# A change to a kernel

A Trainium2 kernel in Tile. Each change is traced through the code before it is run; then its result is given, and at the end why.

## The inputs

From the reference program:

~~~python
D_MODEL = 1024
BATCH = 1
SEQ = 512
DEPTH = 1
CTX_LEN = 256
GRID_W = 64
N_BRANCHES = 2
EPS = 1e-6
F32 = jnp.float32
DN_HEADS = 8
DN_DK = 128
DN_DV = 128
DN_CONV = 5
DN_CHUNK = 64
MLA_HEADS = 8
MLA_Q_RANK = 384
MLA_KV_RANK = 256
MLA_NOPE = 128
MLA_ROPE = 64
MLA_QK_DIM = MLA_NOPE + MLA_ROPE
MLA_V = 128
Q_BLOCK = 128
ROPE_BASE = 10000.0
N_EXPERTS = 16
EC_CAPACITY = 2
EXPERT_FF = 1408
DN_QKV_DIM = 2 * DN_HEADS * DN_DK + DN_HEADS * DN_DV
OFF_Z = DN_QKV_DIM
OFF_ALPHA = OFF_Z + DN_HEADS * DN_DV
OFF_BETA = OFF_ALPHA + 2 * DN_HEADS
OFF_CQ = OFF_BETA + 2 * DN_HEADS
OFF_CKV = OFF_CQ + MLA_Q_RANK
OFF_KROPE = OFF_CKV + MLA_KV_RANK
OFF_GATE = OFF_KROPE + MLA_ROPE
D_IN = OFF_GATE + N_BRANCHES * D_MODEL
IN_OFFSETS = (OFF_Z, OFF_ALPHA, OFF_BETA, OFF_CQ, OFF_CKV, OFF_KROPE, OFF_GATE)
kernel_name = "hybrid_deltanet_mla_ec_moe_dit_block"
_drawn_inputs = setup_inputs
def setup_inputs(seed: int = 0) -> dict:
    key = jax.random.key(seed)
    ks = jax.random.split(key, 26)
    d = D_MODEL
    nrm = lambda k, shape, scale: jax.random.normal(k, shape, F32) * scale
    gain = lambda k, n: 1.0 + 0.02 * jax.random.normal(k, (DEPTH, n), F32)
    dt = jnp.exp(jax.random.uniform(ks[10], (DEPTH, 2, DN_HEADS), F32, math.log(1e-3), math.log(1e-1)))
    return {
        'x': nrm(ks[0], (BATCH, SEQ, d), 1.0),
        'c': nrm(ks[1], (BATCH, d), 1.0),
        'ctx': nrm(ks[2], (BATCH, CTX_LEN, d), 1.0),
        'c_ctx': nrm(ks[3], (d,), 1.0),
        'ada_w': nrm(ks[4], (DEPTH, d, 6 * d), d ** -0.5),
        'ada_b': nrm(ks[5], (DEPTH, 6 * d), 0.02),
        'norm1_g': gain(ks[6], d),
        'norm2_g': gain(ks[7], d),
        'w_in': nrm(ks[8], (DEPTH, d, D_IN), d ** -0.5),
        'conv_w': nrm(ks[9], (DEPTH, DN_CONV, DN_QKV_DIM), DN_CONV ** -0.5),
        'a_log': jnp.log(jax.random.uniform(ks[11], (DEPTH, 2, DN_HEADS), F32, 1.0, 16.0)),
        'dt_bias': dt + jnp.log(-jnp.expm1(-dt)),
        'dn_norm_g': gain(ks[12], DN_DV),
        'w_out_a': nrm(ks[13], (DEPTH, DN_HEADS * DN_DV, d), (DN_HEADS * DN_DV) ** -0.5),
        'q_a_norm_g': gain(ks[14], MLA_Q_RANK),
        'w_uq': nrm(ks[15], (DEPTH, MLA_Q_RANK, MLA_HEADS * MLA_QK_DIM), MLA_Q_RANK ** -0.5),
        'kv_a_norm_g': gain(ks[16], MLA_KV_RANK),
        'w_ukv': nrm(ks[17], (DEPTH, MLA_KV_RANK, MLA_HEADS * (MLA_NOPE + MLA_V)), MLA_KV_RANK ** -0.5),
        'q_norm_g': gain(ks[18], MLA_QK_DIM),
        'k_norm_g': gain(ks[19], MLA_QK_DIM),
        'w_out_b': nrm(ks[20], (DEPTH, MLA_HEADS * MLA_V, d), (MLA_HEADS * MLA_V) ** -0.5),
        'w_o': nrm(ks[21], (DEPTH, d, d), d ** -0.5),
        'router_w': nrm(ks[22], (DEPTH, d, N_EXPERTS), d ** -0.5),
        'w_gate': nrm(ks[23], (DEPTH, N_EXPERTS, d, EXPERT_FF), d ** -0.5),
        'w_up': nrm(ks[24], (DEPTH, N_EXPERTS, d, EXPERT_FF), d ** -0.5),
        'w_down': nrm(ks[25], (DEPTH, N_EXPERTS, EXPERT_FF, d), EXPERT_FF ** -0.5),
    }
def setup_inputs(seed=0):
    import zlib
    import numpy as np
    out = dict(_drawn_inputs(seed))
    spreads = {}
    factors = {'norm1_g': 3.512,
     'norm2_g': 2.926,
     'dn_norm_g': 4.648,
     'q_a_norm_g': 8.0,
     'kv_a_norm_g': 8.0,
     'q_norm_g': 8.0,
     'k_norm_g': 8.0}
    for name, (base, spread) in spreads.items():
        noise = np.random.default_rng([zlib.crc32(name.encode()), seed]).standard_normal(out[name].shape)
        drawn = base * np.exp(spread * noise) if base else spread * noise
        out[name] = jnp.asarray(drawn.astype(out[name].dtype))
    for name, factor in factors.items():
        out[name] = (out[name] * factor).astype(out[name].dtype)
    return out
~~~

## The kernel

This version passes the check below. Parts that the changes do not touch are left out, as marked.

~~~python
import math
from contextlib import ExitStack
from itertools import chain
import numpy as np
import concourse.bass as bass
import concourse.tile as tile
from concourse import mybir
from concourse._compat import with_exitstack
F32 = mybir.dt.float32
F32R = mybir.dt.float32r
BF16 = mybir.dt.bfloat16
AF = mybir.ActivationFunctionType
OP = mybir.AluOpType
AX = mybir.AxisListType
PSUM = bass.MemoryType.PSUM
DRAM = bass.MemoryType.DRAM
P = 128
D = 1024
KT = 8
SEQ = 512
CTX = 256
TOK = SEQ + CTX
NH = 8
EPS = 1e-6
RANK_Q = 384
RANK_KV = 256
ROPE = 64
QKD = 192
NE = 16
CAP = 64
FF = 1408
C_Q, C_K, C_V, C_Z, C_AL, C_CQ, C_CKV, C_KR, C_GT = 0, 1024, 2048, 3072, 4096, 4128, 4512, 4768, 4832
PRM = dict(yh=2, ne=2, me=7, eb=5, xl=4, zr=3.5, ring=(3, 1, 2, 6, 7, 8, 0, 4, 5), d3=3, ma=1, s3=1, r3=1.5, p0=40, h0=41, jc=100, c1=5, c2=1, ql=7, ql2=1, xe='ddap', p2=1, pin=7, qb=1, sl=0, wb=2, da=3, rb=3, mf=0, wv=1, yl=14, ai=4, am=130, ph=112, pp=113, va=110, sc=120, ld=1.22, la=1.0, lm=1.44, cm=1.03, stop=0, seed=None, gc=(0, 0, 4, 16, 16), ch=3, hp=0, rk=20, rz=30, rc=40, rg=25, ra=45, aa=2, lat=1.0, zp=1, gpre=1, ahead=6, rgate=10)
STEP_F = [4, 5, 0, 1, 2, 3]
STEP_B = [5, 4, 3, 2, 1, 0]
_COLS = {}
# ... lines 37 to 39 left out
    parts = [
        ("ident", (p == f)),
        ("nh", np.full((P, 1), -0.5)),
        ("half", np.full((P, 1), 0.5)),
        ("ones", np.ones((P, P))),
        ("nsel16", -1.0 * (p % 32 == np.arange(NE)[None, :])),
# ... lines 46 to 69 left out
CONST = _const_array()
class _Job:
    def __init__(self, gen, after, lock):
        self.gen, self.after, self.need, self.guard = gen, list(after), lock, None
        self.done, self.ready, self.holds = False, 0.0, False
class _Emit:
    def __init__(self):
        self.jobs, self.clock, self.owner = [], 0.0, None
    def add(self, rank, gen, after=(), lock=False):
        j = _Job(gen, after, lock)
        j.rank = rank
        self.jobs.append(j)
        self.jobs.sort(key=lambda x: x.rank)
        return j
# ... lines 84 to 114 left out
    def until(self, *jobs):
        while any(not j.done for j in jobs):
            self.step()
def mm3(nc, out, wh, wl, xh, xl, first, last):
    nc.tensor.matmul(out, wh, xh, start=first, stop=False)
    nc.tensor.matmul(out, wh, xl, start=False, stop=False)
    nc.tensor.matmul(out, wl, xh, start=False, stop=last)
class _Pinned:
    def __init__(self, tc, engine):
        self._tc, self._e = tc, engine
    def __getattr__(self, name):
        f = getattr(self._e, name)
        return lambda *a, **kw: self._tc.keep_in_program_order(f(*a, **kw))
@with_exitstack
def hybrid_block(ctx: ExitStack, tc: tile.TileContext, I, out, dbg=None):
    nc = tc.nc
    dbg = dbg or {}
    def tap(name, ap):
        if name in dbg:
            nc.sync.dma_start(dbg[name], ap)
    def opened(**kw):
        cm = tc.tile_pool(bufs=1, **kw)
        return cm.__enter__(), lambda: cm.__exit__(None, None, None)
    def kept(**kw):
        return ctx.enter_context(tc.tile_pool(bufs=1, **kw))
    LATE = dict(reuse_waits="tile")
    NCST = _COLS["cos"][0]
    cp = kept(name="cp")
    ce, ce_close = opened(name="ce")
    sm_cm = tc.tile_pool(name="sm", bufs=2)
    sm = sm_cm.__enter__()
    dr = kept(name="dr", space=DRAM)
    st_cm = tc.tile_pool(name="st", bufs=2)
    st = st_cm.__enter__()
# ... lines 149 to 152 left out
    def pmm(shape, name):
        return ps.tile(shape, F32, tag="mm", name=name, bufs=2)
    flip = [0]
    def ptr(shape, name):
        flip[0] ^= 1
        return ps.tile(shape, F32, tag=f"t{flip[0]}", name=name)
    def pdn(shape, name):
        return psd.tile(shape, F32, tag="dn", name=name, bufs=4)
    CUT = [0, _COLS["half"][1], _COLS["iota"][1], NCST]
    csts = [pool.tile([P, b - a], F32, name=f"cst{i}") for i, (pool, a, b) in enumerate(zip((cp, cp, ce), CUT, CUT[1:]))]
    nc.sync.dma_start(csts[0], I["cst"][:, 0:CUT[1]])
    def K(n):
        a, b = _COLS[n]
        i = sum(a >= c for c in CUT[1:])
        return csts[i][:, a - CUT[i]:b - CUT[i]]
    ident = K("ident")
    ya_d = [dr.tile([2 * P, SEQ], F32, name=f"ya_d{p}") for p in range(4)]
    yb_d = [dr.tile([2 * P, SEQ], F32, name=f"yb_d{p}") for p in range(4)]
    ma_d = dr.tile([D, SEQ], F32, name="ma_d")
    cq_d = dr.tile([RANK_Q, SEQ], F32, name="cq_d")
    ckv_d = dr.tile([RANK_KV, TOK], F32, name="ckv_d")
    gt_d = dr.tile([2 * D, SEQ], F32, name="gt_d")
    mod_d = dr.tile([2, D], F32, name="mod_d")
    def rsqrt(out_ap, in_ap, scale):
        nc.gpsimd.tensor_scalar(out_ap, in_ap, scale, EPS, op0=OP.mult, op1=OP.add)
        nh = K("nh")
        for _ in range(len(out_ap.shape) - 2):
            nh = nh.unsqueeze(2)
        nc.gpsimd.tensor_tensor(out_ap, out_ap, nh.to_broadcast(list(out_ap.shape)), op=OP.pow)
    cl = ce.tile([P, KT, 32], F32, name="cl")
# ... lines 183 to 186 left out
    abw = gp.tile([P, KT, 96], F32, name="abw")
    alv = gp.tile([P, 2, 16], F32, name="alv")
    vw, vw_close = opened(name="vw")
    vr, vr_close = opened(name="vr")
    VR = vr.tile([P, 2, P], F32, name="VR")
    xn = []
    for t in range(6):
        xt = vw.tile([P, D], F32, name=f"xt{t}")
        src = I["x"][0, t * P:(t + 1) * P, :] if t < 4 else I["ctx"][0, (t - 4) * P:(t - 3) * P, :]
        nc.sync.dma_start(xt, src)
        xn.append(xt)
    row = 0
    VOFF = {}
# ... lines 200 to 210 left out
    ss0 = vr.tile([P, 6], F32, name="ss0")
    junk0 = st.tile([P, D], BF16, tag="whi", name="junk0")
    XT = vr.tile([P, KT, TOK], F32, name="XT")
    VT = cp.tile([P, row], F32, name="VT")
    CW = ce.tile([P, 120], F32, name="CW")
    V = lambda n: VT[:, VOFF[n][0]:VOFF[n][1]]
    CWv = CW.rearrange("p (t f) -> p t f", t=5)
    mods = {}
    def ada(q, raw_tile, banks, ahead):
        raws, pa = [], []
        def load(n):
            for k in range(len(raws), min(KT, n)):
                raw = raw_tile(f"aw{q}_{k}")
                nc.sync.dma_start(raw, I["ada_w"][0, k * P:(k + 1) * P, q * D:(q + 1) * D])
                raws.append(raw)
        for k0 in (0, 4):
# ... lines 227 to 241 left out
        r = cp.tile([P, KT, 2], F32, name=f"mod{q}")
        b0 = VOFF["ada_b"][0] + q * KT
        for k0 in (0, 4):
# ... lines 245 to 251 left out
        yield 0.9, 1, None if q in (2, 5) else "-"
        if q in (2, 5):
            pr = banks([KT, P], f"pr{q}")
            rc = ce.tile([P, KT], F32, name=f"rc{q}")
            nc.vector.tensor_copy(rc, r[:, :, 0])
            nc.tensor.transpose(pr, rc, ident)
            rr = ce.tile([KT, P], F32, name=f"rr{q}")
# ... lines 259 to 261 left out
    def load_split(src, kt, m, name, lo_eng=None, tiles=None):
        raw, wh, wl = tiles or (st.tile([P, kt, m], F32, tag="raw", name=f"raw_{name}", **RAW),
                                st.tile([P, kt, m], F32R, tag="whi", name=f"wh_{name}", **WB),
                                st.tile([P, kt, m], F32R, tag="wlo", name=f"wl_{name}", **WB))
        issued[name] = nc.sync.dma_start(raw, src).ins
        nc.scalar.activation(wh, raw, AF.Copy)
        (lo_eng or nc.gpsimd).tensor_sub(wl, raw, wh.bitcast(F32))
        return wh, wl
    em = _Emit()
    em.tc = tc
    NB = 4
    TE, SE, VE, GP = (_Pinned(tc, e) for e in (nc.tensor, nc.scalar, nc.vector, nc.gpsimd))
    HT = [hp.tile([P, 2, 2, 2, SEQ], F32R, tag=f"h{i}", name=f"ht{i}") for i in range(2)]
    HT = [HT[i // 2][:, i % 2] for i in range(NB)]
    HC = hq.tile([P, 3, 2, 2, CTX], F32R, tag="V", name="hc0")
    HC = [HC[:, i] for i in range(3)] + [hq.tile([P, 2, 2, CTX], F32R, tag="QN", name="hc1")]
    hx = lambda k, l: HT[k // 2][:, k % 2, l]
    hc = lambda k, l: HC[k // 2][:, k % 2, l]
    SEG = ((slice(0, 512), 0), (slice(512, TOK), 1))
    md = ce.tile([P, NB, 2, 2, 2], F32, name="md")
    gs1 = ce.tile([P, NB, 2, 2], F32, name="gs1")
    FIRST = (("k0", C_K), ("q0", C_Q), ("v0", C_V), ("k1", C_K + P))
    first = {}
    aq, raws = [], []
    def load_block(i):
        a = vr.tile([P, 2, KT, 2 * P], F32, tag="aq", name=f"aq{i}", bufs=3)
        for l in (1, 0):
            nc.sync.dma_start(a[:, l], I["ada_w"][0, :, l * D + i * 256:l * D + i * 256 + 256].rearrange("(k p) c -> p k c", p=P))
        aq.append(a)
    def load_first(j):
        nm, c0 = FIRST[j]
        raw = st.tile([P, KT, P], F32, tag="raw", name=f"raw_{nm}")
        nc.sync.dma_start(raw, w_in[:, :, c0:c0 + P])
        raws.append(raw)
    def split_first(j):
        nm, _ = FIRST[j]
        if j < 2:
            w = [st.tile([P, KT, P], F32R, tag=("whi", "wlo")[l], name=f"wf{j}{l}") for l in range(2)]
        else:
            w = [vw.tile([P, KT, P], F32R, tag=f"xt{2 * j - 2 + l}", name=f"wf{j}{l}") for l in range(2)]
        SE.activation(w[0], raws[j], AF.Copy)
        GP.tensor_sub(w[1], raws[j], w[0].bitcast(F32))
        first[nm] = (w, pdn([P, 512], f"pl_{nm}"))
    def vectors():
        pt = ptr([P, 2, P], "ptv")
        TE.transpose(pt[:, 0, :row], VR[:row, 0, :], ident[:row, :row])
        TE.transpose(pt[:, 1, :120], VR[:120, 1, :], ident[:120, :120])
        VE.tensor_copy(VT, pt[:, 0, :row])
        VE.tensor_copy(CW, pt[:, 1, :120])
        SE.activation(cl[:, :, 0:2].rearrange("p k m -> p m k"),
                      VT[:, 0:16].rearrange("p (m k) -> p m k", k=KT), AF.Silu)
    def norm(t):
        SE.activation(junk0, xn[t], AF.Square, accum_out=ss0[:, t:t + 1])
        rsqrt(ss0[:, t:t + 1], ss0[:, t:t + 1], 1.0 / D)
        VE.tensor_scalar(xn[t], xn[t], ss0[:, t:t + 1], None, op0=OP.mult)
    def tokens(k):
        pl = (pmm if k in (4, 5) else pdn)([P, 512], f"pl{k}")
        for t in range(4):
            TE.transpose(pl[:, t * P:(t + 1) * P], xn[t][:, k * P:(k + 1) * P], ident)
        if k < 4:
            VE.tensor_copy(XT[:, k, 0:512], pl)
        else:
            SE.activation(XT[:, k, 0:512], pl, AF.Copy)
    def tokens_ctx(k):
        pc = ptr([P, 256], f"pcx{k}")
        for t in range(2):
            TE.transpose(pc[:, t * P:(t + 1) * P], xn[4 + t][:, k * P:(k + 1) * P], ident)
        SE.activation(XT[:, k, 512:], pc, AF.Copy)
    def modulate(i):
        pa = pmm([P, 512], f"pa{i}")
        for l in (1, 0):
            for k0 in (0, 4):
                for g in range(4):
                    TE.matmul(pa[32 * g:32 * g + 32, l * 256:l * 256 + 256], cl[:, k0 + g, :],
                              aq[i][:, l, k0 + g], start=(k0 == 0), stop=(k0 == 4))
        m = vw.tile([P, 512], F32, tag="ms", name=f"ms{i}", bufs=2)
        SE.activation(m, pa, AF.Copy)
        yield
        pc = ptr([P, 4, P], f"pc{i}")
        for k in range(4):
            TE.transpose(pc[:, k], m[:, k * P:(k + 1) * P], ident)
        VE.tensor_reduce(md[:, i].rearrange("p l k j -> p (l k) j"),
                         pc.rearrange("p k (g j) -> p k j g", g=4)[:, :, 0:2], axis=AX.X, op=OP.add)
        b0 = VOFF["ada_b"][0]
        ab_ = VT[:, b0:b0 + 2 * KT].rearrange("p (l k) -> p l k", l=2)[:, :, 2 * i:2 * i + 2]
        VE.tensor_add(md[:, i], md[:, i], ab_.unsqueeze(3).to_broadcast([P, 2, 2, 2]))
        VE.scalar_tensor_tensor(gs1[:, i], md[:, i, 1], 1.0,
                                V("norm1_g")[:, 2 * i:2 * i + 2].unsqueeze(2).to_broadcast([P, 2, 2]),
                                op0=OP.add, op1=OP.mult)
        yield
        for sl, j in SEG:
            if j:
                yield
            for kk in range(2):
                k, h = 2 * i + kk, (HC if j else HT)[i][:, kk]
                if j == 0:
                    ys[kk] = vw.tile([P, TOK], F32, tag=f"xt{kk}", name=f"hm{k}")
                y = ys[kk]
                SE.activation(h[:, 0], XT[:, k, sl], AF.Identity, bias=md[:, i, 0, kk, j:j + 1],
                              scale=gs1[:, i, kk, j:j + 1])
                VE.tensor_scalar(y[:, sl], XT[:, k, sl], gs1[:, i, kk, j:j + 1], md[:, i, 0, kk, j:j + 1],
                                 op0=OP.mult, op1=OP.add)
                (GP if j else VE).tensor_sub(h[:, 1], y[:, sl], h[:, 0].bitcast(F32))
        yield
    ys = {}
    def begin(i, *names):
        for nm in names:
            w, pl = first[nm]
            for q, l in ((0, 0), (0, 1), (1, 0)):
                for k in (2 * i, 2 * i + 1):
                    TE.matmul(pl, w[q][:, k], hx(k, l), start=(k + q + l == 0), stop=(k == KT - 1 and q == 1))
    load_block(0)
    load_first(0)
    load_first(1)
    load_block(1)
    load_first(2)
    load_block(2)
    load_first(3)
    load_block(3)
    nc.sync.dma_start(abw[:, :, 0:32], w_in[:, :, C_AL:C_AL + 32])
    nc.sync.dma_start(abw[:, :, 32:96], w_in[:, :, C_KR:C_KR + 64])
    nc.sync.dma_start(alv[:, 0], I["a_log"].rearrange("o a b -> o (a b)").to_broadcast([P, 16]))
    nc.sync.dma_start(alv[:, 1], I["dt_bias"].rearrange("o a b -> o (a b)").to_broadcast([P, 16]))
    for i in (1, 2):
        nc.sync.dma_start(csts[i], I["cst"][:, CUT[i]:CUT[i + 1]])
    m = [modulate(i) for i in range(NB)]
    for t in range(4):
        norm(t)
    vectors()
    tokens(0)
    norm(4)
    tokens(1)
    norm(5)
    for k in range(2, KT):
        tokens(k)
    for k in range(2):
        tokens_ctx(k)
    next(m[0])
    split_first(0)
    next(m[0])
    next(m[0])
    split_first(1)
    split_first(2)
    next(m[1])
    next(m[1])
    begin(0, "k0", "q0")
    next(m[1])
    begin(0, "v0")
    begin(1, "k0", "q0", "v0")
    for k in range(2, KT):
        tokens_ctx(k)
    next(m[0])
    split_first(3)
    next(m[2])
    next(m[2])
    begin(0, "k1")
    next(m[2])
    next(m[1])
    begin(2, "k0", "q0")
    next(m[3])
    begin(2, "v0")
    next(m[3])
    begin(1, "k1")
    next(m[3])
    next(m[2])
    begin(2, "k1")
    begin(3, "k0", "q0", "v0", "k1")
    next(m[3])
    vr_close()
    abh = st.tile([P, KT, 96], F32R, tag="whi", name="abh")
    abl = st.tile([P, KT, 96], F32R, tag="wlo", name="abl")
# ... lines 433 to 441 left out
        pc = pmm([P, 256], f"pc_{name}") if ctx_ else None
# ... lines 443 to 455 left out
    ab = st.tile([P, 6, 96], F32, name="ab", bufs=1)
    beta = st.tile(G3, F32, name="beta", bufs=1)
    gg = st.tile(G3, F32, name="gg", bufs=1)
    eg = st.tile(G3, F32, name="eg", bufs=1)
    neg = st.tile(G3, F32, name="neg", bufs=1)
    aT = st.tile(G3, F32, name="aT", bufs=1)
    dss = st.tile(G3, F32, name="dss", bufs=1)
    def gates():
        pl, pc = yield from proj(0, 96, "ab", True, (abh, abl))
        abT = gp.tile([96, TOK], F32, name="abT")
# ... lines 466 to 474 left out
        xg = gp.tile(G3, F32, name="xg")
        e = gp.tile(G3, F32, name="e")
        u = gp.tile(G3, F32, name="u")
        lnu = gp.tile(G3, F32, name="lnu")
# ... lines 479 to 487 left out
        z0 = gp.tile(G3, F32, name="z0")
# ... lines 489 to 504 left out
        dsc = gp.tile(G3, F32, name="dsc")
# ... lines 506 to 519 left out
    junk = st.tile([P, QKD], BF16, name="junk", bufs=1)
    def conv(pl, pc, ft, y, name):
        n_ = TOK if pc is not None else SEQ
        x = cx.tile([P, TOK], F32, tag="cx", name=f"cx_{name}", bufs=3)
        w = lambda j: CWv[:, j, ft:ft + 1]
        segs = [(pl, 0, SEQ)] + ([(pc, SEQ, CTX)] if pc is not None else [])
        for src, o, n in segs:
            nc.scalar.activation(x[:, o:o + n], src, AF.Copy)
        for src, o, n in segs:
# ... lines 529 to 534 left out
    def to_tokens(y, nt, name):
        for t0 in range(0, nt, 4):
            n = min(4, nt - t0)
            p_ = ptr([P, 4, P], f"ptn_{name}{t0}")
            for t in range(n):
                nc.tensor.transpose(p_[:, t], y[:, (t0 + t) * P:(t0 + t + 1) * P], ident)
            yield p_, t0, n
    def power(out_ap, in_ap, which):
        c = K(which)
        for _ in range(len(out_ap.shape) - 2):
            c = c.unsqueeze(2)
        nc.gpsimd.tensor_tensor(out_ap, in_ap, c.to_broadcast(list(out_ap.shape)), op=OP.pow)
    QK, QV, Z = {}, {}, {}
    NK, SK, RQ = {}, {}, {}
    def pair_tiles(p):
        if p in QK:
            return
        pool = dp if p % 2 else dq
        QK[p] = pool.tile([P, 2, 2, TOK], F32, tag="qk", name=f"qk{p}")
        QV[p] = pool.tile([P, 2, SEQ + TOK], F32, tag="qv", name=f"qv{p}")
        NK[p] = sm.tile([P, 6, 2], F32, tag="nk", name=f"nk{p}")
        SK[p] = sm.tile([P, 6, 2], F32, tag="sk", name=f"sk{p}")
        RQ[p] = sm.tile([P, 4, 2], F32, tag="rq_", name=f"rq_{p}")
# ... lines 558 to 562 left out
        pl, pc = yield from proj(C_K + h * P, P, f"k{h}", True)
# ... lines 564 to 586 left out
    def head_v(h):
        p, a = divmod(h, 2)
        pair_tiles(p)
        y = cx.tile([P, TOK], F32, tag="cy", name=f"cy{h}", bufs=1)
        pl, pc = yield from proj(C_V + h * P, P, f"v{h}", True)
        conv(pl, pc, 16 + h, y, f"v{h}")
        yield 0, 8, "-"
        vt = QV[p][:, a, 512:].rearrange("p (t d) -> p t d", d=P)
        for p_, t0, m in to_tokens(y, 6, f"v{h}"):
            nc.vector.tensor_mul(vt[:, t0:t0 + m], p_[:, :m],
                                 SK[p][:, t0:t0 + m, a:a + 1].to_broadcast([P, m, P]))
        yield 0.7, 1, None
    def head_z(h):
        p, a = divmod(h, 2)
        Z[h] = dp.tile([P, SEQ], F32, tag="z", name=f"z{h}", bufs=2)
        pl, _ = yield from proj(C_Z + h * P, P, f"z{h}")
        nc.scalar.activation(Z[h], pl, AF.Silu)
        yield 0, 1, "-"
    def spill(c0, dst, i, nm, ctx_=False):
        pl, pc = yield from proj(c0 + i * P, P, f"{nm}{i}", ctx_)
        f = cx.tile([P, TOK], F32, tag="cx", name=f"f{nm}{i}", bufs=3) if ctx_ or not late else \
            late[0].tile([P, SEQ], F32, tag="f", name=f"f{nm}{i}", bufs=4)
        nc.scalar.activation(f[:, :SEQ], pl, AF.Copy)
        if ctx_:
            nc.scalar.activation(f[:, SEQ:], pc, AF.Copy)
        nc.sync.dma_start(dst[i * P:(i + 1) * P, :], f[:, :TOK if ctx_ else SEQ])
        yield 0, 1, "-"
    late, DN, held = [], {}, []
    def prepare(p):
        qk, qv = QK[p], QV[p]
        if p < 3:
            W = kv.tile([P, 24, P], F32, tag="V", name=f"W{p}")
            A = kv.tile([P, 16, P], F32, tag="A", name=f"A{p}")
            A = [A[:, 0:8], A[:, 8:16]]
        else:
            W = hq.tile([P, 24, P], F32, tag="V", name=f"W{p}")
            A = [hq.tile([P, 8, P], F32, tag="QN", name=f"A{p}0"),
                 late[0].tile([P, 8, P], F32, tag="A", name=f"A{p}1")]
# ... lines 625 to 628 left out
        ik = sm.tile([P, 6, 2], F32, tag="ik", name=f"ik{p}")
        bp = sm.tile([P, 6, 2, 2], F32, tag="bp", name=f"bp{p}")
        dsp = sm.tile([P, 6, 2], F32, tag="dsp", name=f"dsp{p}")
# ... lines 632 to 636 left out
        def decay(t):
            lat = t < 4
            GH = pdn([P, 4, P], f"GH{p}{t}")
# ... lines 640 to 644 left out
            Dm = kv.tile([P, 4, P], F32, tag="D", name=f"D{p}{t}", bufs=2)
# ... lines 646 to 654 left out
        def use(t, GH, Dm):
# ... lines 656 to 666 left out
            if lat:
                Dp = dp.tile([P, 2, P], F32, tag="Dp", name=f"Dp{p}{t}")
# ... lines 669 to 682 left out
    def inverse(p):
        W, A, bp, _ = DN[p]
        inv = dp.tile([P, 3, 32, 32], F32, tag="inv", name=f"inv{p}")
        E = kv.tile([P, 24, 64], F32, tag="E", name=f"E{p}")
# ... lines 687 to 694 left out
        for j in range(31):
            n = 31 - j
            tmp = dp.tile([P, 272], F32, tag="tmp", name=f"tmp{p}{j}", bufs=2)
# ... lines 698 to 703 left out
        VX = inv[:, 0].rearrange("p i m -> p (i m)").rearrange("p (m i) -> p m i", i=32)
        XR = inv[:, 1].rearrange("p i m -> p (i m)").rearrange("p (m i) -> p m i", i=32)
# ... lines 706 to 758 left out
        lo, hi = slice(0, 64), slice(64, 128)
        def first(m0):
            pY = pdn([P, 8, 64], f"pY2{p}{m0}")
            for m in range(m0, m0 + 8):
                dirn = (m // 2) % 2
                rhs = W[lo, m, lo] if dirn else E[lo, m, :]
                nc.tensor.matmul(pY[hi, m - m0], W[lo, m, hi], rhs, start=True, stop=True)
            nc.scalar.activation(Y2[hi, m0:m0 + 8], pY[hi], AF.Copy, scale=-1.0)
# ... lines 767 to 789 left out
        if p == 3:
            A1 = dp.tile([P, 8, P], F32, tag="inv", name="A31")
# ... lines 792 to 794 left out
    def scan(p, zjobs):
# ... lines 796 to 801 left out
        O = dp.tile([P, 4, 2, P], F32, tag="O", name=f"O{p}")
        S = [None, None]
        T = lambda tag, nm, bufs=2: dp.tile([P, 2, P], F32, tag=tag, name=nm, bufs=bufs)
# ... lines 805 to 875 left out
        r = sm.tile([P, 4, 2], F32, name=f"ro{p}", tag="ro")
# ... lines 877 to 885 left out
        while not all(j.done for j in zjobs):
# ... lines 887 to 896 left out
    def add_heads(p, after=()):
        A_jobs[p] = []
        for h in (2 * p, 2 * p + 1):
            for f in (head_k, head_q, head_v):
                j = em.add(PRM['rk'] + p, f(h), after=list(after) + seq[-PRM['ch']:len(seq) - PRM['ch'] + 1], lock=True)
                seq.append(j)
                A_jobs[p].append(j)
# ... lines 904 to 910 left out
    ones_b = cp.tile([P, 2, P], BF16, name="ones_b")
# ... lines 912 to 916 left out
    def raw4(n):
        rot[0] += 1
        return st.tile([P, D], F32, tag=("raw", "whi", "wlo")[rot[0] % 3], name=n)
# ... lines 920 to 932 left out
    def add_ada(qs, rank, after):
        for q in qs:
            aj.append(em.add(rank, ada(q, raw4, pmm, PRM['ahead']), after=after + aj[-1:], lock=True))
            aj[-1].guard = lambda: held
# ... lines 937 to 948 left out
    cqs = ml.tile([P, 3, 2, SEQ], F32R, name="cqs")
    ckvs = ml.tile([P, 2, 2, TOK], F32R, name="ckvs")
    trig = kv.tile([P, 2, 4, ROPE], F32, tag="D", name="trig", bufs=2)
    vecs = kv.tile([P, 4 * P], F32, tag="D", name="vecs", bufs=2)
    gq, gk, mq, rkv, sspe, rkv2 = (vecs[:, a:b] for a, b in zip((0, 192, 384, 388, 394, 400), (192, 384, 388, 394, 400, 406)))
    ke = kv.tile([P, 2048], F32, tag="A", name="ke")
# ... lines 955 to 957 left out
    def rope(eng, x, tmp, rep, outs):
        s5 = sinT.rearrange("p t (a b f) -> p t a b f", a=2, b=2)
        x6 = x.rearrange("p t h (a b f) -> p t h a b f", a=2, b=2)
        t6 = tmp.rearrange("p t h (a b f) -> p t h a b f", a=2, b=2)
        for b in range(2):
            for a_ in range(2):
                eng.tensor_mul(t6[:, :, :, a_, b], x6[:, :, :, a_, 1 - b],
                               s5[:, :, a_, b].unsqueeze(2).to_broadcast([P, 4, rep, 16]))
        eng.tensor_mul(x, x, cosT.unsqueeze(2).to_broadcast([P, 4, rep, ROPE]))
        for o in outs:
            eng.tensor_add(o, x, tmp)
    w_uq = I["w_uq"][0].rearrange("(k p) c -> p k c", p=P)
    w_ukv = I["w_ukv"][0].rearrange("(k p) c -> p k c", p=P)
    WQ, WKV = {}, {}
    def load_wq(p):
        WQ[p] = early[0] if p == 1 else (at if p % 2 else ml).tile([P, 2, 3, 384], F32R, tag="u", name=f"wq{p}")
        for k0, n in ((0, 2), (2, 1)):
            raw = st.tile([P, n, 384], F32, tag="raw", name=f"wqr{p}{k0}")
            nc.sync.dma_start(raw, w_uq[:, k0:k0 + n, p * 384:(p + 1) * 384])
            nc.scalar.activation(WQ[p][:, 0, k0:k0 + n], raw, AF.Copy)
            nc.gpsimd.tensor_sub(WQ[p][:, 1, k0:k0 + n], raw, WQ[p][:, 0, k0:k0 + n].bitcast(F32))
    def load_wkv(p):
        WKV[p] = load_split(w_ukv[:, :, p * 512:(p + 1) * 512], 2, 512, f"ukv{p}")
        held.append(p)
    def compressed():
        rawq = ml.tile([P, 2304], F32, tag="u", name="crawq")[:, 0:1536].rearrange("p (k t) -> p k t", k=3)
        rawk = kv.tile([P, 2, TOK], F32, tag="E", name="crawk")
        sq = ke[:, 0:1536]
        U = kv.tile([P, 24, P], F32, tag="V", name="U_").rearrange("p a t -> p (a t)")
# ... lines 987 to 1000 left out
        for nm, raw, sq, n, nt, dst, gn, sums in (("q", rawq, sq.rearrange("p (k t) -> p k t", k=3), 3, 4, cqs, "q_a_norm_g", mq),
# ... lines 1002 to 1023 left out
            yield 0.6, 0.5 if nm == "q" else 2.5, None
    def split_evac(src, hi, lo):
        nc.scalar.activation(hi, src, AF.Copy)
        nc.vector.tensor_sub(lo, src, hi.bitcast(F32))
    hold = []
    QN_, KN_, VT_, RK_, U_, RQN = {}, {}, {}, {}, {}, {}
    HD, PM = {}, {}
    def prep_q(p):
# ... lines 1032 to 1034 left out
        W_ = WQ[p]
        qn = qno if p % 2 else kv.tile([P, 4, 2, QKD], F32, tag="E", name=f"qn{p}")
        rq = sm.tile([P, 2, 4, 2], F32, tag="rq", name=f"rq{p}")
# ... lines 1038 to 1051 left out
        U = pool.tile([P, 2304], F32, tag="u", name=f"U{p}")
# ... lines 1053 to 1058 left out
    def prep_kv(p):
# ... lines 1060 to 1063 left out
        Vt = (hq if p % 2 else kv).tile([P, 6, 2, 2, P], F32R, tag="V", name=f"V{p}")
        rk = sm.tile([P, 6, 2], F32, tag="rk", name=f"rk{p}")
# ... lines 1066 to 1085 left out
        rkn = sm.tile([P, 6, 2], F32, tag="rkn", name=f"rkn{p}")
# ... lines 1087 to 1091 left out
    def prep_head(h):
# ... lines 1093 to 1096 left out
        if not HD:
            hold.append(hp.tile([P, 4096], F32R, tag="h0", name="kq"))
        kq = hold[0]
        QN = (at if h % 2 else hq).tile([P, 2, SEQ], F32R, tag="QN", name=f"QN{h}")
        QA = kq[:, 3072 + h % 2 * 512:3584 + h % 2 * 512]
        if h % 2:
            KN = at.tile([P, 2, TOK], F32R, tag="KN", name=f"KN{h}")
            KA = at.tile([P, TOK], F32R, tag="KA", name=f"KA{h}")
            KL = at.tile([64, TOK], F32R, tag="KL", name=f"KL{h}")
        else:
            KN, KA, KL = kq[:, 0:1536].rearrange("p (l t) -> p l t", l=2), kq[:, 1536:2304], kq[0:64, 2304:3072]
# ... lines 1108 to 1135 left out
    def scores(h):
        QN, QA, KN, KA, KL = HD[h]
        Pm = early[1][h] if h < 2 else at.tile([P, 4, TOK], F32, tag="Pm", name=f"Pm{h}", bufs=2)
        for t in range(4):
            q_ = slice(t * P, (t + 1) * P)
            mx = sm.tile([P, 4], F32, tag="mx", name=f"mx{h}{t}", bufs=4)
            s_ = pss.tile([P, 2, 512], F32, tag="S", name=f"pS{h}{t}", bufs=2)
# ... lines 1143 to 1159 left out
    def values(h):
        p, a = divmod(h, 2)
        Pm, Vt = PM[h], VT_[p]
        po = ps.tile([P, SEQ], F32, tag="t1", name=f"po{h}")
        prev = None
        for kt_ in range(7):
            if kt_ < 6:
                p_ = ps.tile([P, SEQ], F32, tag="t0", name=f"pPT{h}{kt_}")
                for t in range(4):
                    nc.tensor.transpose(p_[:, t * P:(t + 1) * P], Pm[:, t, kt_ * P:(kt_ + 1) * P], ident)
                PT = at.tile([P, 2, SEQ], F32R, tag="PT", name=f"PT{h}{kt_}", bufs=2) if h or kt_ > 1 else early[2][kt_]
# ... lines 1171 to 1183 left out
    def add_pair(p):
        prev = [jh[2 * p - 3]] if p > 1 else [jc]
        jq[p] = em.add(PRM['pp'] if p else PRM['p0'], prep_q(p), after=prev)
        jkv[p] = em.add(PRM['pp'] if p else PRM['p0'], prep_kv(p), after=prev + ([jv[2 * p - 3]] if p > 1 else []))
    def add_prep(h):
        p = h // 2
        jh[h] = em.add(PRM['ph'] if h else PRM['h0'], prep_head(h), after=[jq[p], jkv[p]] + ([js[h - 2]] if h > 1 else []) +
                       ([jh[h - 1]] if h % 2 else []), lock=True)
    def add_att(h):
        js[h] = em.add(PRM['sc'], scores(h), after=[jh[h]] + ([js[h - 1]] if h else []) + ([jv[h - 2]] if h > 1 else []))
        jv[h] = em.add(PRM['va'], values(h), after=[js[h]] + ([jv[h - 1]] if h else []))
    add_pair(0)
    em.until(*zj[3])
    odd = hp.tile([P, 4096], F32, tag="h1", name="odd")
# ... lines 1198 to 1204 left out
    at, at_close = opened(name="at", **LATE)
    early = [at.tile([P, 2, 3, 384], F32R, tag="u", name="wq1"),
             [at.tile([P, 4, TOK], F32, tag="Pm", name=f"Pm{h}", bufs=2) for h in range(2)],
             [at.tile([P, 2, SEQ], F32R, tag="PT", name=f"PT0{k}", bufs=2) for k in range(2)]]
# ... lines 1209 to 1224 left out
    def load_y(tiles, src, nm):
        for k in range(4):
            raw = st.tile([P, 2, SEQ], F32, tag="raw", name=f"yraw{nm}{k}", **RAW)
            nc.sync.dma_start(raw, src[k].rearrange("(k p) t -> p k t", p=P))
            y = tiles[k]
            nc.scalar.activation(y[:, :, 0], raw, AF.Copy)
            (nc.gpsimd if k % 2 or nm == "b" else nc.vector).tensor_sub(y[:, :, 1], raw, y[:, :, 0].bitcast(F32))
            yield 0, PRM["yl"] if nm == "b" else 1, None
    def gates_of(i, nm, dt):
        if i:
            gm = room[0].tile([P, 3, SEQ], F32, tag=("yo", "hd")[dt // PRM["yh"] % 2], name=f"gr{nm}{dt}", bufs=2)
            gr = gm[:, 0]
        else:
            if not gra:
                gra.append(hq.tile([P, 2, SEQ], F32, tag="QN", name="gra"))
# ... lines 1240 to 1247 left out
    QB = (nc.scalar, nc.sync, nc.gpsimd)[PRM["qb"]]
# ... lines 1249 to 1257 left out
        pa = pmm([P, SEQ], f"pm{nm}{dt}")
# ... lines 1259 to 1264 left out
    def out_a(Y):
        for dt in range(KT):
            if dt >= PRM["eb"] and room and len(early_b) < PRM['ne']:
                early_b.append(gates_of(1, "b", len(early_b)))
            gr, _ = gates_of(0, "a", dt)
            pa = yield from branch(0, "a", Y, dt, gr)
            nc.vector.tensor_mul(gr, pa, gr)
            nc.sync.dma_start(ma_d[dt * P:(dt + 1) * P, :], gr)
            yield 0, 0, None
    Ya = [ya.tile([P, 2, 2, SEQ], F32R, name=f"Ya{k}") for k in range(4)]
# ... lines 1275 to 1288 left out
    st_cm = tc.tile_pool(name="st3", bufs=2, **LATE)
    st = st_cm.__enter__()
    RAW["bufs"] = PRM["rb"]
    WB["bufs"] = PRM["wb"]
    Yb = [b.tile([P, 4, 2, SEQ], F32R, tag="big", name=f"Yb{i}") for i, b in enumerate((big, bg1))]
# ... lines 1294 to 1299 left out
    xm = [xp.tile([P, D], F32, name=f"xm{t}") for t in range(4)]
    m5 = xp.tile([P, 512], F32, name="m5")
    mo, mo_close = opened(name="mo", side="right", **LATE)
    MG = mo.tile([P, KT, 2, SEQ], F32R, name="MG")
    mod2 = mo.tile([P, D], F32, name="mod2")
    gr_p, gr_close = opened(name="grq", side="right", **LATE)
    rw = gr_p.tile([P, KT, NE], F32, name="rw")
    rwz = gr_p.tile([P, KT, 32], F32, name="rwz")
    rb = gr_p.tile([P, NE, KT], F32, name="rb")
    rs = gr_p.tile([P, NE], F32, name="rs")
    def late_loads():
        nc.scalar.dma_start(mod2, mod_d[0:1, :].to_broadcast([P, D]))
        for t in range(4):
            nc.scalar.dma_start(xm[t], I["x"][0, t * P:(t + 1) * P, :])
        for h in range(2):
            nc.scalar.dma_start(m5[64 * h:64 * h + 64], mod_d[1:2, h * 512:(h + 1) * 512].to_broadcast([64, 512]))
# ... lines 1316 to 1329 left out
    def load_wo(n, W_):
        for k in range(0, KT, 2):
            raw = st.tile([P, 2, 512], F32, tag="raw", name=f"woraw{n}{k}", **RAW)
            issued[f"woraw{n}{k}"] = nc.sync.dma_start(raw, I["w_o"][0, k * P:(k + 2) * P, n * 512:(n + 1) * 512].rearrange("(k p) t -> p k t", p=P)).ins
            if PRM['mf']:
                nc.gpsimd.tensor_mul(raw, raw, mod2[:, n * 512:(n + 1) * 512].unsqueeze(1).to_broadcast([P, 2, 512]))
            w2 = W_[k // 2]
            nc.scalar.activation(w2[:, :, 0], raw, AF.Copy)
            (nc.gpsimd if k % 4 else nc.vector).tensor_sub(w2[:, :, 1], raw, w2[:, :, 0].bitcast(F32))
            yield 0, 3, None
    WO0 = wx.tile([P, KT, 2, 512], F32R, tag="wx", name="WO0")
    WO = {0: [WO0[:, 2 * k:2 * k + 2] for k in range(4)]}
# ... lines 1342 to 1344 left out
    WO1 = [b.tile([P, 4, 2, 512], F32R, tag="big", name=f"WO1{i}") for i, b in enumerate((big, bg1))]
# ... lines 1346 to 1348 left out
    gs2 = xp.tile([P, KT], F32, name="gs2")
# ... lines 1350 to 1358 left out
    lb = xp.tile([P, NE], F32, name="lb")
    nc.vector.tensor_copy(lb, plb)
    nc.vector.tensor_mul(rwz[:, :, 0:NE], rw, gs2.unsqueeze(2).to_broadcast([P, KT, NE]))
    r2 = xp.tile([P, 5], F32, name="r2")
    m8 = xp.tile([NE, 8], F32, name="m8")
    m1 = xp.tile([P, 4], F32, name="m1")
    s1 = xp.tile([P, 4], F32, name="s1")
    nlg = xp.tile([P, 4, NE], F32, name="nlg")
    aff = xp.tile([P, 4, NE], F32, name="aff")
    slot = xp.tile([P, 4, NE], F32, name="slot")
    psr, psr_close = opened(name="psr", space=PSUM, **LATE)
    pa = psr.tile([NE, SEQ], F32, name="paT")
    cand = ex.tile([NE, CAP + 2 * P], F32, tag="og", name="cand")
    ident_b = xp.tile([NE, NE], BF16, name="ident_b")
    nc.vector.tensor_copy(ident_b, ident[:NE, :NE])
    def top(src, work, dst):
        for r in range(CAP // 8):
            best = dst[:, 8 * r:8 * r + 8] if dst is not None else m8
            nc.vector.max(best, src)
            if r < CAP // 8 - 1:
                nc.vector.match_replace(work, best, src, -1.0)
            src = work
    for n in range(2):
        if n:
            X2 = wx.tile([P, 4, 2, D], F32R, tag="wx", name="X2")
        for t in range(4):
            for c0, w in ((0, 256), (256, 256)) if n and t == 3 else ((0, 512),):
# ... lines 1386 to 1393 left out
                else:
                    tm = gr_p.tile([P, 512], F32, tag="gr", name=f"tm{n}{t}{c0}", bufs=2)
# ... lines 1396 to 1399 left out
            xT = gr_p.tile([P, KT, P], F32, tag="xT", name=f"xT{t}", bufs=2)
            x_ = gr_p.tile([P, D], F32, tag="x2", name=f"x2{t}")
# ... lines 1402 to 1418 left out
            zq = gr_p.tile([P, P], F32, tag="zq", name=f"zq{t}", bufs=2)
# ... lines 1420 to 1436 left out
            elif PRM["xe"][t] == "p":
                xn = gr_p.tile([P, D], F32, tag="x2", name=f"xn{t}")
                nc.gpsimd.tensor_scalar(xn, xm[t], r2[:, ts_], None, op0=OP.mult)
                nc.gpsimd.tensor_sub(X2[:, t, 1], xn, X2[:, t, 0].bitcast(F32))
            elif PRM["xe"][t] == "a":
                xn = gr_p.tile([P, D], F32, tag="x2", name=f"xn{t}")
# ... lines 1443 to 1456 left out
    GE = 4
    GW = GE * CAP
    XE = big.tile([P, 2, KT, GW], F32, tag="big", name="XE")
    OH = rp.tile([P, 4, GE, CAP], F32R, name="OH")
# ... lines 1461 to 1463 left out
    ge = ex.tile([NE, 2, SEQ], BF16, tag="og", name="ge")
# ... lines 1465 to 1470 left out
    mk = xp.tile([P, 2, 4, NE], BF16, name="mk")
# ... lines 1472 to 1484 left out
    ps3 = ctx.enter_context(tc.tile_pool(name="ps3", bufs=1, space=PSUM, reuse_waits="tile"))
    pe = lambda shape, tag, name, bufs=2: ps3.tile(shape, F32, tag=tag, name=name, bufs=bufs)
# ... lines 1487 to 1491 left out
        for k0 in (0, 2, 4, 6) if g else (2, 0, 4, 6):
# ... lines 1493 to 1505 left out
    ring0 = {k: k[0].tile([P, 3072], F32, tag=k[1], name=f"ring_{k[1]}") for k in ring}
    ring = [ring[i] for i in PRM["ring"]]
    npc = [0]
    def piece(m, name):
        slot_ = ring[npc[0] % len(ring)]
        npc[0] += 1
        w = ring0.pop(slot_, None)
        if w is None:
            w = slot_[0].tile([P, 3072], F32, tag=slot_[1], name=name)
        return w.rearrange("p (k f) -> p k f", k=3) if m == D else w[:, :2 * FF].rearrange("p (k f) -> p k f", k=2)
    halves = {}
    for k, tag in ((0, "hd"), (1, "hd"), (6, "yo"), (7, "yo")):
        halves[k] = ex.tile([P, FF], F32, tag=tag, name=f"w_gate0_{k}", bufs=2)
# ... lines 1519 to 1521 left out
    FA = 768
    ga = chain.from_iterable(gather(g) for g in range(4))
    GSTEP = {(0, "w_gate", 2): 2, (0, "w_gate", 4): 2}
    GSTEP.update({(e, "w_gate", k0): 1 for e in (1, 2, 4, 5, 8, 9) for k0 in (0, 4)})
    CH = ((0, 320), (320, 448))
    ys_ = []
    for e in range(NE):
        pg = [pe([P, 448], "g", f"pg{e}{c}") for c in range(2)]
        pu = [pe([P, 448], "u", f"pu{e}{c}") for c in range(2)]
        for nm, dst in (("w_gate", pg), ("w_up", pu)):
# ... lines 1532 to 1550 left out
        og = ex.tile([P, 4, 2, CAP], F32, tag="og", name=f"og{e}")
# ... lines 1552 to 1557 left out
        yo = ex.tile([P, 3, 512], F32R, tag="yo", name=f"yo{e}", bufs=2)
        oT = yo[:, 2].rearrange("p (t s) -> p t s", t=4)
        nc.vector.tensor_scalar(oT, p_, 0.0, None, op0=OP.is_gt)
        gs = ex.tile([P, 1], F32, tag="gs", name=f"gs{e}", bufs=2)
        nc.vector.reduce_sum(gs, p_.rearrange("p t s -> p (t s)"), axis=AX.X)
        hh = ex.tile([P, 2, FA], F32, tag="hd", name=f"hd{e}", bufs=2)
# ... lines 1564 to 1612 left out
_INS = ["x", "c", "ctx", "c_ctx", "ada_w", "ada_b", "norm1_g", "norm2_g", "w_in", "conv_w", "a_log", "dt_bias",
        "dn_norm_g", "w_out_a", "q_a_norm_g", "w_uq", "kv_a_norm_g", "w_ukv", "q_norm_g", "k_norm_g", "w_out_b",
        "w_o", "router_w", "w_gate", "w_up", "w_down"]
def kernel(**inputs):
# ... lines 1617 to 1622 left out
    for n, a in given.items():
        arrays[f"in_{n}_dram"] = a
        aps[n] = nc.dram_tensor(f"in_{n}_dram", a.shape, mybir.dt.from_np(a.dtype), kind="ExternalInput").ap()
    out = nc.dram_tensor("out_0_dram", (1, SEQ, D), F32, kind="ExternalOutput").ap()
# ... lines 1627 to 1631 left out
~~~

## The check

Each version is built for the chip and then run in the instruction-level simulator with its race detector on. The run must end, and the outputs must be finite and agree with the reference within bounds. A version can fail by a data race, a semaphore race, a deadlock, NaN or inf, wrong values, a read of memory that it has not written, or a refusal by the build. The simulator fills memory that was never written with NaN and refuses most reads of bytes that still belong to an earlier tile. Tile gives a tile its slot at its first write; tiles of one tag take their slots in the order in which the code first writes them, while other ready work may be reordered; a deadlock over slots is found when the kernel is built. The race detector takes semaphore waits and drains, with what follows from them, as order. Queue order serves between TensorE's matmuls and transposes, except in the row-tile case below; on another engine it does not order a compute instruction's write after an earlier compute instruction's read, whatever the distance. It also counts as data races, when nothing orders them, two engines on one PSUM bank and 32-partition quadrant, reads included; two matmuls from different row tiles of one tiling mode into one bank and quadrant; and two Pool instructions in which different Q7 cores both read or both write the same 16 partitions, the cores being counted from each operand's start partition. A wait on an engine's compute instruction covers its earlier compute instructions. Most reads of SBUF or PSUM bytes last written under another tensor's name are refused, padding included.

## Change 1, to the kernel above

~~~diff
--- before.py
+++ after.py
@@ -190,10 +190,9 @@
     vr, vr_close = opened(name="vr")
     VR = vr.tile([P, 2, P], F32, name="VR")
     xn = []
-    for t in range(6):
+    for t in range(4):
         xt = vw.tile([P, D], F32, name=f"xt{t}")
-        src = I["x"][0, t * P:(t + 1) * P, :] if t < 4 else I["ctx"][0, (t - 4) * P:(t - 3) * P, :]
-        nc.sync.dma_start(xt, src)
+        nc.sync.dma_start(xt, I["x"][0, t * P:(t + 1) * P, :])
         xn.append(xt)
     row = 0
     VOFF = {}
@@ -283,25 +282,32 @@
     FIRST = (("k0", C_K), ("q0", C_Q), ("v0", C_V), ("k1", C_K + P))
     first = {}
     aq, raws = [], []
-    def load_block(i):
-        a = vr.tile([P, 2, KT, 2 * P], F32, tag="aq", name=f"aq{i}", bufs=3)
-        for l in (1, 0):
-            nc.sync.dma_start(a[:, l], I["ada_w"][0, :, l * D + i * 256:l * D + i * 256 + 256].rearrange("(k p) c -> p k c", p=P))
-        aq.append(a)
+    def load_block(i, parts=(1, 0)):
+        if len(aq) == i:
+            aq.append(vr.tile([P, 2, KT, 2 * P], F32, tag="aq", name=f"aq{i}", bufs=3))
+        for l in parts:
+            nc.sync.dma_start(aq[i][:, l], I["ada_w"][0, :, l * D + i * 256:l * D + i * 256 + 256].rearrange("(k p) c -> p k c", p=P))
+    def load_ctx():
+        a = vr.tile([P, 2, KT, 2 * P], F32, tag="aq", name="xctx", bufs=3).rearrange("p l k c -> p (l k c)")
+        for t in range(2):
+            xn.append(a[:, t * D:(t + 1) * D])
+            nc.sync.dma_start(xn[4 + t], I["ctx"][0, t * P:(t + 1) * P, :])
     def load_first(j):
         nm, c0 = FIRST[j]
         raw = st.tile([P, KT, P], F32, tag="raw", name=f"raw_{nm}")
         nc.sync.dma_start(raw, w_in[:, :, c0:c0 + P])
         raws.append(raw)
-    def split_first(j):
+    def split_hi(j):
         nm, _ = FIRST[j]
         if j < 2:
             w = [st.tile([P, KT, P], F32R, tag=("whi", "wlo")[l], name=f"wf{j}{l}") for l in range(2)]
         else:
             w = [vw.tile([P, KT, P], F32R, tag=f"xt{2 * j - 2 + l}", name=f"wf{j}{l}") for l in range(2)]
         SE.activation(w[0], raws[j], AF.Copy)
-        GP.tensor_sub(w[1], raws[j], w[0].bitcast(F32))
-        first[nm] = (w, pdn([P, 512], f"pl_{nm}"))
+        first[nm] = [w, None]
+    def split_lo(j):
+        w = first[FIRST[j][0]][0]
+        VE.tensor_sub(w[1], raws[j], w[0].bitcast(F32))
     def vectors():
         pt = ptr([P, 2, P], "ptv")
         TE.transpose(pt[:, 0, :row], VR[:row, 0, :], ident[:row, :row])
@@ -311,7 +317,8 @@
         SE.activation(cl[:, :, 0:2].rearrange("p k m -> p m k"),
                       VT[:, 0:16].rearrange("p (m k) -> p m k", k=KT), AF.Silu)
     def norm(t):
-        SE.activation(junk0, xn[t], AF.Square, accum_out=ss0[:, t:t + 1])
+        j = junk0 if t < 4 else vw.tile([P, D], BF16, tag="ms", name=f"junk{t}", bufs=2)
+        SE.activation(j, xn[t], AF.Square, accum_out=ss0[:, t:t + 1])
         rsqrt(ss0[:, t:t + 1], ss0[:, t:t + 1], 1.0 / D)
         VE.tensor_scalar(xn[t], xn[t], ss0[:, t:t + 1], None, op0=OP.mult)
     def tokens(k):
@@ -327,19 +334,19 @@
         for t in range(2):
             TE.transpose(pc[:, t * P:(t + 1) * P], xn[4 + t][:, k * P:(k + 1) * P], ident)
         SE.activation(XT[:, k, 512:], pc, AF.Copy)
-    def modulate(i):
+    def ada_block(i):
         pa = pmm([P, 512], f"pa{i}")
         for l in (1, 0):
             for k0 in (0, 4):
                 for g in range(4):
                     TE.matmul(pa[32 * g:32 * g + 32, l * 256:l * 256 + 256], cl[:, k0 + g, :],
                               aq[i][:, l, k0 + g], start=(k0 == 0), stop=(k0 == 4))
-        m = vw.tile([P, 512], F32, tag="ms", name=f"ms{i}", bufs=2)
-        SE.activation(m, pa, AF.Copy)
-        yield
+        ms[i] = vw.tile([P, 512], F32, tag="ms", name=f"ms{i}", bufs=2)
+        SE.activation(ms[i], pa, AF.Copy)
+    def columns(i):
         pc = ptr([P, 4, P], f"pc{i}")
         for k in range(4):
-            TE.transpose(pc[:, k], m[:, k * P:(k + 1) * P], ident)
+            TE.transpose(pc[:, k], ms[i][:, k * P:(k + 1) * P], ident)
         VE.tensor_reduce(md[:, i].rearrange("p l k j -> p (l k) j"),
                          pc.rearrange("p k (g j) -> p k j g", g=4)[:, :, 0:2], axis=AX.X, op=OP.add)
         b0 = VOFF["ada_b"][0]
@@ -348,85 +355,88 @@
         VE.scalar_tensor_tensor(gs1[:, i], md[:, i, 1], 1.0,
                                 V("norm1_g")[:, 2 * i:2 * i + 2].unsqueeze(2).to_broadcast([P, 2, 2]),
                                 op0=OP.add, op1=OP.mult)
-        yield
-        for sl, j in SEG:
-            if j:
-                yield
-            for kk in range(2):
-                k, h = 2 * i + kk, (HC if j else HT)[i][:, kk]
-                if j == 0:
-                    ys[kk] = vw.tile([P, TOK], F32, tag=f"xt{kk}", name=f"hm{k}")
-                y = ys[kk]
-                SE.activation(h[:, 0], XT[:, k, sl], AF.Identity, bias=md[:, i, 0, kk, j:j + 1],
-                              scale=gs1[:, i, kk, j:j + 1])
-                VE.tensor_scalar(y[:, sl], XT[:, k, sl], gs1[:, i, kk, j:j + 1], md[:, i, 0, kk, j:j + 1],
-                                 op0=OP.mult, op1=OP.add)
-                (GP if j else VE).tensor_sub(h[:, 1], y[:, sl], h[:, 0].bitcast(F32))
-        yield
-    ys = {}
+    def modulate(i, j):
+        sl = SEG[j][0]
+        for kk in range(2):
+            k, h = 2 * i + kk, (HC if j else HT)[i][:, kk]
+            y = vw.tile([P, SEQ], F32, tag=f"xt{kk}", name=f"hm{k}{j}")[:, :sl.stop - sl.start]
+            SE.activation(h[:, 0], XT[:, k, sl], AF.Identity, bias=md[:, i, 0, kk, j:j + 1],
+                          scale=gs1[:, i, kk, j:j + 1])
+            VE.tensor_scalar(y, XT[:, k, sl], gs1[:, i, kk, j:j + 1], md[:, i, 0, kk, j:j + 1],
+                             op0=OP.mult, op1=OP.add)
+            VE.tensor_sub(h[:, 1], y, h[:, 0].bitcast(F32))
+    ms = {}
     def begin(i, *names):
         for nm in names:
+            if i == 0:
+                first[nm][1] = pdn([P, 512], f"pl_{nm}")
             w, pl = first[nm]
             for q, l in ((0, 0), (0, 1), (1, 0)):
                 for k in (2 * i, 2 * i + 1):
                     TE.matmul(pl, w[q][:, k], hx(k, l), start=(k + q + l == 0), stop=(k == KT - 1 and q == 1))
-    load_block(0)
+    load_block(0, (1,))
     load_first(0)
+    load_block(0, (0,))
     load_first(1)
     load_block(1)
     load_first(2)
     load_block(2)
+    load_block(3)
     load_first(3)
-    load_block(3)
+    load_ctx()
     nc.sync.dma_start(abw[:, :, 0:32], w_in[:, :, C_AL:C_AL + 32])
     nc.sync.dma_start(abw[:, :, 32:96], w_in[:, :, C_KR:C_KR + 64])
     nc.sync.dma_start(alv[:, 0], I["a_log"].rearrange("o a b -> o (a b)").to_broadcast([P, 16]))
     nc.sync.dma_start(alv[:, 1], I["dt_bias"].rearrange("o a b -> o (a b)").to_broadcast([P, 16]))
     for i in (1, 2):
         nc.sync.dma_start(csts[i], I["cst"][:, CUT[i]:CUT[i + 1]])
-    m = [modulate(i) for i in range(NB)]
     for t in range(4):
         norm(t)
     vectors()
-    tokens(0)
+    for k in range(4):
+        tokens(k)
+    split_hi(0)
+    split_lo(0)
+    for k in range(4, KT):
+        tokens(k)
+    ada_block(0)
+    split_hi(1)
+    columns(0)
+    modulate(0, 0)
+    split_lo(1)
+    begin(0, "k0", "q0")
+    ada_block(1)
+    split_hi(2)
+    columns(1)
+    modulate(1, 0)
+    begin(1, "k0", "q0")
+    ada_block(2)
+    split_lo(2)
+    begin(0, "v0")
+    columns(2)
+    modulate(2, 0)
+    begin(1, "v0")
+    ada_block(3)
+    begin(2, "k0")
+    columns(3)
+    modulate(3, 0)
+    begin(2, "q0", "v0")
+    split_hi(3)
+    split_lo(3)
+    begin(3, "k0")
     norm(4)
-    tokens(1)
     norm(5)
-    for k in range(2, KT):
-        tokens(k)
-    for k in range(2):
+    begin(3, "q0", "v0")
+    for k in range(4):
         tokens_ctx(k)
-    next(m[0])
-    split_first(0)
-    next(m[0])
-    next(m[0])
-    split_first(1)
-    split_first(2)
-    next(m[1])
-    next(m[1])
-    begin(0, "k0", "q0")
-    next(m[1])
-    begin(0, "v0")
-    begin(1, "k0", "q0", "v0")
-    for k in range(2, KT):
+    begin(0, "k1")
+    begin(1, "k1")
+    for k in range(4, KT):
         tokens_ctx(k)
-    next(m[0])
-    split_first(3)
-    next(m[2])
-    next(m[2])
-    begin(0, "k1")
-    next(m[2])
-    next(m[1])
-    begin(2, "k0", "q0")
-    next(m[3])
-    begin(2, "v0")
-    next(m[3])
-    begin(1, "k1")
-    next(m[3])
-    next(m[2])
+    for i in range(NB):
+        modulate(i, 1)
     begin(2, "k1")
-    begin(3, "k0", "q0", "v0", "k1")
-    next(m[3])
+    begin(3, "k1")
     vr_close()
     abh = st.tile([P, KT, 96], F32R, tag="whi", name="abh")
     abl = st.tile([P, KT, 96], F32R, tag="wlo", name="abl")
~~~

### Trace

1. The hunks, in order.
   - The xt loop covers t=0..3 only. The `vw` tags xt4 and xt5 now hold only wf30 and wf31.
   - `load_block` takes `parts`, and `load_ctx` adds a fifth tile, `xctx`, on `vr` tag "aq" (3 slots).
   - `split_first` becomes `split_hi` (SE) and `split_lo` (VE instead of GP). The `pdn` tile is no longer made there.
   - `norm` uses a BF16 tile on tag "ms" for t>=4.
   - `modulate` is cut into `ada_block`, `columns` and `modulate(i, j)`. The dict `ms` is new, `ys` goes, and hm tiles are [P, SEQ] per (k, j).
   - `begin` makes the PSUM tile when i == 0.
   - The load order and the schedule are rewritten.

2. Indices. `load_block(0, (1,))` finds `len(aq) == 0` and appends; `load_block(0, (0,))` finds length 1 and only issues the second DMA. i=1, 2, 3 each append once. Both halves of every aq tile are therefore written. In `load_ctx`, "p l k c -> p (l k c)" gives 2*8*256 = 4096 columns. Pieces 0:1024 and 1024:2048 become xn[4] and xn[5], since `xn` has four entries by then. Columns 2048 and up are never written. Do any reads touch them? `norm` uses just the 1024-wide piece and `tokens_ctx` k*128..k*128+127 of it, so none do.

3. Tag "aq": aq0, aq1 and aq2 fill three slots. aq3 needs aq0 released, which follows `ada_block(0)`. xctx needs aq1 released, which follows `ada_block(1)`. Could the sync queue close a cycle? Its order is aq0[1], raw_k0, aq0[0], raw_q0, aq1, raw_v0, aq2, aq3, raw_k1, xctx, abw, alv, csts.
   - raw_v0 (tag "raw", two slots) waits for `split_hi(0)` and `split_lo(0)`, which need raw_k0 and sit before any ada matmul.
   - aq3 waits for `ada_block(0)`, which needs aq0 and `cl`.
   - raw_k1 waits for `split_lo(1)`, which follows `modulate(0, 0)` on VE and needs aq0 and raw_q0.
   - xctx waits for `ada_block(1)`, which needs aq1, issued earlier.

   Every wait points at work fed by earlier loads. The csts behind xctx are pieces 1 and 2. `CUT` puts everything up to "half", so ident and nh, in piece 0, which is loaded at the start.

4. Tag "whi" (two slots): junk0, wf00, wf10, abh. wf10 takes junk0's slot. Does a later `norm` still hold junk0 when `split_hi(1)` wants it? `j = junk0 if t < 4 else ...` makes norm(3) its last accessor, and norm(3) is far ahead of `split_hi(1)`. Had norm(4) kept junk0, SE's pinned order would have locked; the branch prevents that. Tag "wlo": wf01 and wf11 take the two slots, and abl waits for wf11, whose last reader is `begin(3, "q0", "v0")`.

5. Tag "ms" (two slots, `bufs=2`): ms0, ms1, ms2, ms3, junk4, junk5.
   - ms2 is written after `columns(0)` and ms3 after `columns(1)`.
   - junk4 replaces ms2 after `columns(2)`, and junk5 replaces ms3 after `columns(3)`. Both norms follow `columns(3)`.
   - Sizes: 512*4 = 2048 bytes and 1024*2 = 2048 bytes, so the slot does not grow.

6. xt tags.
   - xt0 carries xn0, then hm00, hm20, hm40, hm60, hm01 and so on. xn0's last reader is `tokens(7)`, before `modulate(0, 0)`.
   - Each hm tile is written by VE and consumed by the next VE subtraction, so the single slot turns over without waiting on anything later.
   - In the j=1 trip the slice is 768-512 = 256 columns: the write and the read use the same `y`, and the tail is left unread.
   - wf20 and wf21 use xt2 and xt3, whose tiles end at `tokens(7)`, ahead of `split_hi(2)`. wf30 and wf31 have xt4 and xt5 to themselves.

7. Are the split weights complete before TensorE reads both halves? k0: `split_hi(0)` and `split_lo(0)` precede `begin(0, "k0", "q0")`. q0: `split_hi(1)` and `split_lo(1)` precede it too. v0: `split_lo(2)` stands directly ahead of `begin(0, "v0")`. k1: `split_hi(3)` and `split_lo(3)` come before `begin(0, "k1")`. The VE subtraction has two SBUF inputs, both from partition 0, so the different-quadrant hang described by the Trainium skill (VectorE: DVE Perf Modes) does not arise. Its F32R output is the form VE already writes to `h[:, 1]`.

8. PSUM slots. "dn" has four: pl0..pl3 fill 0..3, pl6 and pl7 reuse two, then pl_k0, pl_q0, pl_v0 and pl_k1 follow. First-write order equals creation order because `begin` creates the tile at use. Each earlier tile ends with a VE or SE copy into XT that is queued already. "mm": pl4, pl5, pa0..pa3, each emptied by an SE copy. t0 and t1 still alternate: 1 + 4 + 8 = 13 `ptr` calls, so `flip` ends where 13 calls left it before.

9. Accumulation. `start` is true only for k=0, q=0, l=0, in the i=0 call. Sequences by name: k0 has i=0, 1, 2, 3; q0 has 0, 1, 2, 3 (the 2 after `modulate(3, 0)`); v0 has 0, 1, 2, 3; k1 has 0, 1, 2, 3. Each group owns a whole bank ([P, 512] F32), so interleaving clears no other group's bits under the rule in the Trainium skill (PSUM — Partial Sum Buffer). In `ada_block` the l=1 half finishes before the l=0 start in every quadrant, so the cleared bits are no longer needed.

10. Data for those matmuls: `hx(k, l)` needs `modulate(i, 0)`, and each `begin(i, ...)` comes later than its own. `modulate(i, 0)` needs `md` and `gs1` from `columns(i)` and XT[:, k, 0:512] from `tokens`, both ahead. `modulate(i, 1)` runs after `tokens_ctx(7)`, so all eight context slices exist. HC is written for i=0..3, both kk, both halves, before `proj` can read it.

11. Pinned-queue check across engines. TE at `begin(0, "k0", "q0")` waits on VE `split_lo(1)`, which waits on SE `split_hi(1)`, which needs raw_q0 and junk0's slot: no TE successor is involved. TE at `begin(0, "v0")` waits on VE `split_lo(2)`, behind `modulate(1, 0)`, which hangs on `columns(1)`, earlier on TE. `norm(4)` waits on xctx, released by `ada_block(1)`. No cycle forms.

12. Closing and hidden users. `vr_close()` follows the last reads of xctx, XT, aq and ss0. `first[nm]` is now a list of two rather than a tuple; `proj` is partly left out, and ordinary unpacking accepts either. By its use there each entry has a real PSUM tile, set in the i=0 call.

13. Weighing: the riskiest access is xctx in an aq slot, read by `norm(4)`. It closes because `load_ctx` comes after `load_block(3)` in code and its slot waits only on `ada_block(1)`. Second is wf10 in junk0's slot, closed by `j = junk0 if t < 4`. No fault remains on the printed lines; the forecast is a pass.

Verdict before the run: it passes the check (chance of passing: 88 in 100).

### Result

The version passed the check. It also gave the right result on a Trainium2 chip.

## Why change 1 passed

A near version deadlocked:

~~~text
DeadlockException: Deadlock detected!
Tile wf10_263 (needed by I-265, InstActivation from kernel.py::127) is waiting for a slot of tag 'whi' of pool 'st' (bufs=2); all of that tag's slots are held by junk0_131, wf00_216.
Tile raw_k1_159 (needed by I-160, InstDMACopy from kernel.py::298) is waiting for a slot of tag 'raw' of pool 'st' (bufs=2); all of that tag's slots are held by raw_q0_146, raw_v0_151.
Tile xctx_161 (needed by I-162, InstDMACopy from kernel.py::294) is waiting for a slot of tag 'aq' of pool 'vr' (bufs=3); all of that tag's slots are held by aq1_148, aq2_153, aq3_156.
[cut]
~~~

From that version to this one:

~~~diff
--- before.py
+++ after.py
@@ -318,5 +318,6 @@
                       VT[:, 0:16].rearrange("p (m k) -> p m k", k=KT), AF.Silu)
     def norm(t):
-        SE.activation(junk0, xn[t], AF.Square, accum_out=ss0[:, t:t + 1])
+        j = junk0 if t < 4 else vw.tile([P, D], BF16, tag="ms", name=f"junk{t}", bufs=2)
+        SE.activation(j, xn[t], AF.Square, accum_out=ss0[:, t:t + 1])
         rsqrt(ss0[:, t:t + 1], ss0[:, t:t + 1], 1.0 / D)
         VE.tensor_scalar(xn[t], xn[t], ss0[:, t:t + 1], None, op0=OP.mult)
~~~

The change moves the context norms behind all the latent work of ScalarE and VectorE: `norm(4)` and `norm(5)` now follow `begin(3, "k0")` in the code, and their input `xctx` takes an "aq" slot only after `ada_block(1)` has released aq1. Any tile that those late norms still use is held until then. In the near version `SE.activation(junk0, xn[t], ...)` kept junk0 alive on tag "whi", which has two slots.

The message shows the ring. wf10 waits because "whi" is held by junk0 and wf00. wf00 is read as late as `begin(3, "k0")`, and junk0's last accessor is `norm(5)`. `split_hi(1)` therefore cannot write wf10, and SE, kept in program order, does not reach `modulate(0, 0)` or anything after it, and TensorE stops at `begin(0, "k0", "q0")`, ahead of `ada_block(1)`. raw_q0 stays held, so raw_k1 waits, and xctx waits on aq1. Yet the norms that would free junk0 need xctx.

Here `j = junk0 if t < 4 else vw.tile(...)` ends junk0 at `norm(3)`, ahead of `split_hi(1)`. The late scratch takes "ms" slots that ms2 and ms3 leave after `columns(2)` and `columns(3)`. The rule, that a tag's slot is freed only after its tile's last accessor, comes from the message and Tile's slot allocation.

The trace in hindsight. The forecast was right. Step 4 decided it: it named the wf10 and junk0 pair and the closing branch, as the near version's message shows. Step 3 follows the other two links, raw and aq, and step 5 the new scratch on "ms". Recounted: one `ptr` call in `vectors`, four in `columns`, eight in `tokens_ctx` make 13; 512*4 and 1024*2 are both 2048 bytes.

Step 8 is true: ten tiles pass through four slots, pl_v0 and pl_k1 take the slots of pl6 and pl7, and each of the six pl tiles is copied into XT first.

Step 12 rested on left-out `proj`; the pass settles that list for tuple.

To carry over. When a change moves some uses of a shared scratch tile later in a program-ordered schedule, find that tile's new last accessor and check whether a later tile of the same tag must be written before it.
